# A change to a kernel

A Trainium2 kernel in Tile for eight cores. Each change is traced through the code before it is run; then its result is given, and at the end why.

## The reference

~~~python
import math
import jax, jax.numpy as jnp
from jax import lax
import numpy as np
D_MODEL = 1024
BATCH = 1
SEQ = 1024
DEPTH = 1
DEC_BATCH = 1
DEC_SEQ = 4096
PAST_LEN = 128
HEAD_DIM = 64
N_HEADS = 8
KV_HEADS = 2
GROUP = N_HEADS // KV_HEADS
D_ATTN = N_HEADS * HEAD_DIM
D_KV = KV_HEADS * HEAD_DIM
D_CONV = D_MODEL // 2
CONV_GROUPS = 8
D_MIX = D_ATTN + D_CONV
WINDOW = 128
BLOCK = 128
KEY_SPAN = BLOCK + 2 * WINDOW
CONV_K = 31
CONV_PAD = (CONV_K - 1) // 2
PROJ_WIDTH = D_ATTN + 2 * D_KV + D_ATTN + 2 * D_CONV + D_CONV
SPLITS = (D_ATTN, D_ATTN + D_KV, D_ATTN + 2 * D_KV, 2 * D_ATTN + 2 * D_KV,
          2 * D_ATTN + 2 * D_KV + 2 * D_CONV)
EPS = 1e-6
NEG = -1e30
kernel_name = "hymba_swa_conformer_encoder"
def rms_norm(x, g):
    xf = x.astype(jnp.float32)
    y = xf * lax.rsqrt(jnp.mean(xf * xf, axis=-1, keepdims=True) + EPS)
    return (y * g.astype(jnp.float32)).astype(x.dtype)
def layer_norm(x, g, b):
    xf = x.astype(jnp.float32)
    mu = jnp.mean(xf, axis=-1, keepdims=True)
    var = jnp.mean(jnp.square(xf - mu), axis=-1, keepdims=True)
    y = (xf - mu) * lax.rsqrt(var + EPS)
    return (y * g.astype(jnp.float32) + b.astype(jnp.float32)).astype(x.dtype)
def alibi_slopes(n):
    return jnp.asarray([2.0 ** (-8.0 * (h + 1) / n) for h in range(n)], dtype=jnp.float32)
def windowed_gqa(q, k, v, sink):
    B, L, H, Dh = q.shape
    nblk = L // BLOCK
    qb = q.reshape(B, nblk, BLOCK, KV_HEADS, GROUP, Dh)
    kp = jnp.pad(k, ((0, 0), (WINDOW, WINDOW), (0, 0), (0, 0)))
    vp = jnp.pad(v, ((0, 0), (WINDOW, WINDOW), (0, 0), (0, 0)))
    scale = 1.0 / math.sqrt(Dh)
    slopes = alibi_slopes(N_HEADS).reshape(KV_HEADS, GROUP)[:, :, None, None]
    sk = sink.astype(jnp.float32).reshape(KV_HEADS, GROUP)[:, :, None, None]
    qi_idx = jnp.arange(BLOCK)[:, None]
    kj_idx = jnp.arange(KEY_SPAN)[None, :]
    dist = qi_idx - kj_idx + WINDOW
    adist = jnp.abs(dist)
    bias = -slopes * adist.astype(jnp.float32)
    def one_block(i):
        qi = lax.dynamic_index_in_dim(qb, i, axis=1, keepdims=False)
        ki = lax.dynamic_slice_in_dim(kp, i * BLOCK, KEY_SPAN, axis=1)
        vi = lax.dynamic_slice_in_dim(vp, i * BLOCK, KEY_SPAN, axis=1)
        s = jnp.einsum('bqkgd,bskd->bkgqs', qi, ki,
                       preferred_element_type=jnp.float32) * scale + bias
        key_pos = i * BLOCK - WINDOW + kj_idx
        valid = (adist <= WINDOW) & (key_pos >= 0) & (key_pos < L)
        s = jnp.where(valid, s, NEG)
        m = jnp.maximum(jnp.max(s, axis=-1, keepdims=True), sk)
        p = jnp.exp(s - m)
        denom = jnp.sum(p, axis=-1, keepdims=True) + jnp.exp(sk - m)
        w = (p / denom).astype(v.dtype)
        return jnp.einsum('bkgqs,bskd->bqkgd', w, vi)
    out = lax.map(one_block, jnp.arange(nblk))
    return jnp.transpose(out, (1, 0, 2, 3, 4, 5)).reshape(B, L, H * Dh)
def conformer_conv(u, dw_w, dw_b, ln_g, ln_b):
    val, gate = jnp.split(u, 2, axis=-1)
    h = val * jax.nn.sigmoid(gate)
    h = lax.conv_general_dilated(h, dw_w[:, None, :], window_strides=(1,),
                                 padding=[(CONV_PAD, CONV_PAD)],
                                 dimension_numbers=('NWC', 'WIO', 'NWC'),
                                 feature_group_count=D_CONV) + dw_b
    h = layer_norm(h, ln_g, ln_b)
    return jax.nn.silu(h)
def hybrid_layer(x, norm_g, w_in, sink, dw_w, dw_b, ln_g, ln_b, w_out):
    B, L, _ = x.shape
    h = rms_norm(x, norm_g)
    proj = h @ w_in
    q, k, v, g_attn, u_conv, g_conv = jnp.split(proj, SPLITS, axis=-1)
    q = q.reshape(B, L, N_HEADS, HEAD_DIM)
    k = k.reshape(B, L, KV_HEADS, HEAD_DIM)
    v = v.reshape(B, L, KV_HEADS, HEAD_DIM)
    attn = windowed_gqa(q, k, v, sink)
    conv = conformer_conv(u_conv, dw_w, dw_b, ln_g, ln_b)
    mix = jnp.concatenate([attn * jax.nn.silu(g_attn),
                           conv * jax.nn.silu(g_conv)], axis=-1)
    return x + mix @ w_out
def trunk(x, norm_g, w_in, attn_sink, dw_w, dw_b, conv_ln_g, conv_ln_b, w_out, final_g):
    for l in range(DEPTH):
        x = hybrid_layer(x, norm_g[l], w_in[l], attn_sink[l], dw_w[l], dw_b[l],
                         conv_ln_g[l], conv_ln_b[l], w_out[l])
    return rms_norm(x, final_g)
def setup_float32(seed: int = 0) -> dict:
    key = jax.random.key(0)
    ks = jax.random.split(key, 12)
    f32 = jnp.float32
    x_prompt = jax.random.normal(ks[0], (BATCH, SEQ, D_MODEL), f32)
    x_sample = jax.random.normal(ks[1], (DEC_BATCH, DEC_SEQ, D_MODEL), f32)
    norm_g = 1.0 + 0.02 * jax.random.normal(ks[2], (DEPTH, D_MODEL), f32)
    w_in = jax.random.normal(ks[3], (DEPTH, D_MODEL, PROJ_WIDTH), f32) * D_MODEL ** -0.5
    attn_sink = 0.5 * jax.random.normal(ks[4], (DEPTH, N_HEADS), f32)
    dw_w = jax.random.normal(ks[5], (DEPTH, CONV_K, D_CONV), f32) * CONV_K ** -0.5
    dw_b = 0.02 * jax.random.normal(ks[6], (DEPTH, D_CONV), f32)
    conv_ln_g = 1.0 + 0.02 * jax.random.normal(ks[7], (DEPTH, D_CONV), f32)
    conv_ln_b = 0.02 * jax.random.normal(ks[8], (DEPTH, D_CONV), f32)
    w_out = jax.random.normal(ks[9], (DEPTH, D_MIX, D_MODEL), f32) * D_MIX ** -0.5
    final_g = 1.0 + 0.02 * jax.random.normal(ks[10], (D_MODEL,), f32)
    return {"x_prompt": x_prompt, "x_sample": x_sample, "norm_g": norm_g, "w_in": w_in,
            "attn_sink": attn_sink, "dw_w": dw_w, "dw_b": dw_b, "conv_ln_g": conv_ln_g,
            "conv_ln_b": conv_ln_b, "w_out": w_out, "final_g": final_g}
def reference_float32(x_prompt, x_sample, norm_g, w_in, attn_sink, dw_w, dw_b, conv_ln_g, conv_ln_b,
              w_out, final_g):
    y_prompt = trunk(x_prompt, norm_g, w_in, attn_sink, dw_w, dw_b, conv_ln_g, conv_ln_b,
                     w_out, final_g)
    y_sample = trunk(x_sample, norm_g, w_in, attn_sink, dw_w, dw_b, conv_ln_g, conv_ln_b,
                     w_out, final_g)
    return (y_prompt, y_sample)
_drawn_inputs = setup_float32
def setup_float32(seed=0):
    import zlib
    import numpy as np
    out = dict(_drawn_inputs(seed))
    spreads = {}
    factors = {'norm_g': 6.787,
     'attn_sink': 8.0,
     'dw_b': 18.662,
     'conv_ln_g': 34.932,
     'conv_ln_b': 35.617,
     'final_g': 8.497}
    for name, (base, spread) in spreads.items():
        noise = np.random.default_rng([zlib.crc32(name.encode()), seed]).standard_normal(out[name].shape)
        drawn = base * np.exp(spread * noise) if base else spread * noise
        out[name] = __import__('jax').numpy.asarray(drawn.astype(out[name].dtype))
    for name, factor in factors.items():
        out[name] = (out[name] * factor).astype(out[name].dtype)
    return out
def setup_inputs():
    return {k: jnp.asarray(v).astype(jnp.bfloat16) for k, v in setup_float32(0).items()}
def reference(**inputs):
    out = reference_float32(**{k: v.astype(jnp.float32) for k, v in inputs.items()})
    return jax.tree.map(lambda v: v.astype(jnp.bfloat16), out)
~~~

## The kernel

This version passes the check below. Lines that stand in the diff are not repeated here, as marked.

~~~python
import numpy as np
from concourse import bass, mybir
BF = mybir.dt.bfloat16
F32 = mybir.dt.float32
ACT = mybir.ActivationFunctionType
ALU = mybir.AluOpType
D = 1024
NB = 5
T = NB * 128
EPS = 1e-6
SEG = (0, 544)
PADT = 704
GROUPS = [list(range(8))]
def input_shard_spec():
    ax = ("core_a", "core_b", "hbm")
    return {"x_prompt": (None, ax, None), "x_sample": (None, ax, None)}
def _tables():
    q = np.arange(128)[:, None]
    j = np.arange(384)[None, :]
    dist = np.abs(q - j + 128)
    far = np.where(dist <= 128, dist, 1e33).astype(np.float32)
    stack = (np.arange(128)[:, None] % 32 == np.arange(32)[None, :]).astype(np.float32)
    ident = np.eye(128, dtype=np.float32)
    edge = np.zeros((8, 2), np.float32)
    edge[0, 0] = -1e30
    edge[7, 1] = -1e30
    return ident, far, stack, edge
def kernel(tc, ins, outs):
    nc = tc.nc
    V, G, A, PE, SP = nc.vector, nc.gpsimd, nc.scalar, nc.tensor, nc.sync
    ident_np, far_np, stack_np, edge_np = _tables()
    ident_d = nc.inline_tensor(ident_np, "k_ident")
    far_d = nc.inline_tensor(far_np, "k_far")
    stack_d = nc.inline_tensor(stack_np, "k_stack")
    edge_d = nc.inline_tensor(edge_np, "k_edge")
    w_in = ins["w_in"][0]
    w_out_d = ins["w_out"][0]
# ... lines 38 to 95 stand in the diff
        V.tensor_scalar(hprm[:], prm[:], 0.5, None, ALU.mult)
        sink = a.tile([128, 8], F32, name="sink")
# ... lines 98 to 113 stand in the diff
            V.tensor_scalar(wst[32 * j:32 * j + 32, :, :], dwT[:, :, j::4], 0.5, None, ALU.mult)
# ... lines 115 to 190 stand in the diff
        G.tensor_copy(kv[:, :, 5, :], kvr6[:, bass.ds(pid + 2, 1), :, 2, :].squeeze(1))
        G.tensor_copy(kv[:, :, 8, :], kvr6[:, bass.ds(pid + 2, 1), :, 0, :].squeeze(1))
        her6 = her[:].rearrange("p s (b e t) -> p s b e t", b=4, e=4)
        G.tensor_copy(h2[:, :, 544:559], her6[:, bass.ds(pid, 1), :, 2, 0:15].squeeze(1))
# ... lines 195 to 245 stand in the diff
            den = wk.tile([128, 8], F32, name="den")
            V.tensor_tensor(den[:], es[:], sm[:], ALU.add)
            V.tensor_scalar(den[:], den[:], 0.5, None, ALU.mult)
# ... lines 249 to 336 stand in the diff
            if tb < 4:
                dst = outs[1][0].rearrange("(r b p) f -> b p r f", r=8, b=4)[tb]
# ... lines 339 to 341 stand in the diff
~~~

## The check

Each version is built for the chip and then run in the instruction-level simulator with its race detector on. The run must end, and the outputs must be finite and agree with the reference within bounds. A version can fail by a data race, a semaphore race, a deadlock, NaN or inf, wrong values, a read of memory that it has not written, or a refusal by the build. The simulator fills memory that was never written with NaN and refuses most reads of bytes that still belong to an earlier tile. Tile gives a tile its slot at its first write; tiles of one tag take their slots in the order in which the code first writes them, while other ready work may be reordered; a deadlock over slots is found when the kernel is built.

## Change 1, to the kernel above

~~~diff
--- before.py
+++ after.py
@@ -38,58 +38,108 @@
     pid = nc.partition_id()
     from contextlib import ExitStack
     with ExitStack() as top:
-        keep = top.enter_context(tc.sbuf_pool(name="keep", bufs=1))
-        x = keep.tile([128, NB, D], BF, name="x")
-        mixT = keep.tile([128, 8, T], BF, name="mixT")
-        w_out = keep.tile([128, 8, D], BF, name="w_out")
-        fg = keep.tile([128, D], BF, name="fg")
-        identf = keep.tile([128, 128], F32, name="identf")
-        ident = keep.tile([128, 128], BF, name="ident")
-        mhalf = keep.tile([128, 8], F32, name="mhalf")
+        a = top.enter_context(tc.sbuf_pool(name="a", bufs=1))
+        ov = top.enter_context(tc.sbuf_pool(name="ov", bufs=1))
+        wk = top.enter_context(tc.sbuf_pool(name="wk", bufs=2))
         psum = top.enter_context(tc.psum_pool(name="ps", bufs=2))
-        pA = ExitStack()
-        a = pA.enter_context(tc.sbuf_pool(name="a", bufs=1))
-        ov = pA.enter_context(tc.sbuf_pool(name="ov", bufs=1))
-        wk = pA.enter_context(tc.sbuf_pool(name="wk", bufs=2))
-        SP.dma_start(out=identf[:], in_=ident_d[:, :])
+        x = a.tile([128, NB, D], BF, name="x")
+        mixT = a.tile([128, 8, T], BF, name="mixT")
+        w_out = a.tile([128, 8, D], BF, name="w_out")
+        fg = a.tile([128, D], BF, name="fg")
+        ident = a.tile([128, 128], BF, name="ident")
+        mhalf = a.tile([128, 8], F32, name="mhalf")
+        gate = a.tile([128, 8, T], BF, name="gate")
+        hT = a.tile([128, 8, T], BF, name="hT")
+        qT = a.tile([128, 4, T], BF, name="qT")
+        kv = a.tile([128, 2, 9, 128], BF, name="kv")
+        h2 = a.tile([128, 4, PADT], BF, name="h2")
+        def over(shape, dt, name, offset):
+            return ov.tile(shape, dt, name=name, offset=offset)
+        identf = over([128, 128], F32, "identf", 74752)
+        kvr = over([128, 10, 768], BF, "kvr", 54272)
+        her = over([128, 10, 256], BF, "her", 16384)
+        A.dma_start(out=identf[:], in_=ident_d[:, :])
+        ng = a.tile([128, 8], BF, name="ng")
+        G.dma_start(out=ng[:], in_=ins["norm_g"][0].rearrange("(k p) -> p k", p=128))
         for tb in range(4):
             SP.dma_start(out=x[:, tb, :], in_=ins["x_sample"][0, tb * 128:(tb + 1) * 128, :])
         SP.dma_start(out=x[:, 4, :], in_=ins["x_prompt"][0])
-        cols = {"kv": (512, 256), "u": (1280, 1024), "q": (0, 512), "ga": (768, 512), "gc": (2304, 512)}
         w = {}
-        for name in ("kv", "u", "q", "gc", "ga"):
-            c0, n = cols[name]
-            off = {"u": 0, "kv": 16384, "q": 20480}.get(name)
-            w[name] = (a.tile([128, 8, n], BF, name="w_" + name) if off is None
-                       else ov.tile([128, 8, n], BF, name="w_" + name, offset=off))
-        ng = a.tile([128, 8], BF, name="ng")
-        G.dma_start(out=ng[:], in_=ins["norm_g"][0].rearrange("(k p) -> p k", p=128))
-        for name in ("kv", "u", "q", "gc", "ga"):
-            c0, n = cols[name]
-            for h in range(0, n, 512):
-                m = min(512, n - h)
-                SP.dma_start(out=w[name][:, :, h:h + m],
-                             in_=w_in[:, c0 + h:c0 + h + m].rearrange("(k p) n -> p k n", p=128))
-        far = a.tile([128, 384], F32, name="far")
-        G.dma_start(out=far[:], in_=far_d[:, :])
-        stackf = a.tile([128, 32], F32, name="stackf")
-        G.dma_start(out=stackf[:], in_=stack_d[:, :])
-        edge = a.tile([128, 2], F32, name="edge")
-        G.dma_start(out=edge[:], in_=edge_d[bass.ds(pid, 1), :].broadcast_to([128, 2]))
-        dw = a.tile([32, 512], BF, name="dw")
-        G.memset(dw[:], 0.0)
+        offs = {"kv": (512, 256, 16384), "u": (1280, 1024, 0), "ga": (768, 512, 37888), "q": (0, 512, 21504),
+                "gc": (2304, 512, 46080)}
+        for name, (c0, n, off) in offs.items():
+            w[name] = over([128, 8, n], BF, "w_" + name, off)
+        pieces = [("kv", 0, 256), ("u", 512, 512), ("u", 0, 512), ("ga", 0, 512), ("q", 0, 512), ("gc", 0, 512)]
+        for name, h, m in pieces:
+            c0 = offs[name][0]
+            SP.dma_start(out=w[name][:, :, h:h + m],
+                         in_=w_in[:, c0 + h:c0 + h + m].rearrange("(k p) n -> p k n", p=128))
+        SP.dma_start(out=w_out[:], in_=w_out_d.rearrange("(k p) n -> p k n", p=128))
+        V.memset(mhalf[:], -0.5)
+        for s in (0, 9):
+            V.memset(kvr[:, s, :], 0.0)
+        dw = over([32, 512], BF, "dw", 72704)
+        V.memset(dw[:], 0.0)
+        V.memset(h2[:, :, 542:544], 0.0)
+        V.memset(h2[:, :, 702:704], 0.0)
+        he = a.tile([128, 4, 4, 16], BF, name="he")
+        V.memset(he[:], 0.0)
+        onesm = a.tile([128, 128], BF, name="onesm")
+        V.memset(onesm[:], 1.0 / 512)
+        ones1 = a.tile([128, 128], BF, name="ones1")
+        V.memset(ones1[:], 1.0)
+        V.tensor_copy(ident[:], identf[:])
+        ngf = a.tile([128, 8], F32, name="ngf")
+        V.tensor_copy(ngf[:], ng[:])
+        ss = a.tile([128, NB], F32, name="ss")
+        rr = a.tile([128, NB], F32, name="rr")
+        kp = psum.tile([128, 512], F32, name="kp", tag="s", bufs=3)
+        vp = psum.tile([128, 512], F32, name="vp", tag="s", bufs=3)
+        kvp = psum.tile([128, 2, 128], F32, name="kvp", tag="s", bufs=3)
+        for tb in range(NB):
+            junk = wk.tile([128, D], BF, name="junk", tag="t1")
+            A.activation(junk[:], x[:, tb, :], ACT.Square, scale=1.0 / 32, accum_out=ss[:, tb:tb + 1])
+            V.tensor_scalar(ss[:, tb:tb + 1], ss[:, tb:tb + 1], EPS, None, ALU.add)
+            G.tensor_tensor(rr[:, tb:tb + 1], ss[:, tb:tb + 1], mhalf[:, 0:1], ALU.pow)
+            xn = wk.tile([128, D], BF, name="xn", tag="t2")
+            V.tensor_scalar(xn[:], x[:, tb, :], rr[:, tb:tb + 1], None, ALU.mult)
+            tp = psum.tile([128, 8, 128], BF, name="tp", tag="t")
+            for k in range(8):
+                PE.transpose(tp[:, k, :], xn[:, k * 128:(k + 1) * 128], ident[:])
+            tok = slice(tb * 128, (tb + 1) * 128)
+            V.tensor_tensor(hT[:, :, tok], tp[:], ngf[:].unsqueeze(2).broadcast_to([128, 8, 128]), ALU.mult)
+            ko = kp[:, tok] if tb < 4 else kvp[:, 0, :]
+            vo = vp[:, tok] if tb < 4 else kvp[:, 1, :]
+            for k in range(8):
+                PE.matmul(ko, w["kv"][:, k, 0:128], hT[:, k, tok], start=k == 0, stop=k == 7)
+            for k in range(8):
+                PE.matmul(vo, hT[:, k, tok], w["kv"][:, k, 128:256], start=k == 0, stop=k == 7)
+        A.copy(kv[:, 0, 1:5, :].rearrange("p b t -> p (b t)"), kp[:])
+        A.copy(kv[:, 1, 1:5, :].rearrange("p b t -> p (b t)"), vp[:])
+        A.copy(kv[:, :, 7, :], kvp[:])
+        kve = a.tile([128, 2, 3, 128], BF, name="kve")
+        for e, s in enumerate((7, 4, 1)):
+            V.tensor_copy(kve[:, :, e, :], kv[:, :, s, :])
+        with tc.collective(replica_groups=GROUPS, shared_outs=[kvr[:]], sems=1) as cc:
+            inc = cc.remote_dma_broadcast_einops(kvr[:, 1:9, :], kve[:].rearrange("p a b c -> p (a b c)"),
+                                                 remote_sem=cc.sems[0], repeat="R p f -> S p R f")
+            cc.wait_inc(cc.sems[0], inc, acquire=[kvr[:]])
         G.dma_start(out=dw[0:31, :], in_=ins["dw_w"][0])
         prm = a.tile([128, 3, 4], BF, name="prm")
         for i, nm in enumerate(("dw_b", "conv_ln_g", "conv_ln_b")):
             G.dma_start(out=prm[:, i, :], in_=ins[nm][0].rearrange("(b p) -> p b", p=128))
         sinkb = a.tile([128, 8], BF, name="sinkb")
         G.dma_start(out=sinkb[:], in_=ins["attn_sink"][0:1, :].broadcast_to([128, 8]))
+        stackf = a.tile([128, 32], F32, name="stackf")
+        G.dma_start(out=stackf[:], in_=stack_d[:, :])
+        far = over([128, 384], F32, "far", 69632)
+        G.dma_start(out=far[:], in_=far_d[:, :])
+        edge = a.tile([128, 2], F32, name="edge")
+        G.dma_start(out=edge[:], in_=edge_d[bass.ds(pid, 1), :].broadcast_to([128, 2]))
         G.dma_start(out=fg[:], in_=ins["final_g"][None, :].broadcast_to([128, D]))
-        SP.dma_start(out=w_out[:], in_=w_out_d.rearrange("(k p) n -> p k n", p=128))
-        V.tensor_copy(ident[:], identf[:])
-        G.memset(mhalf[:], -0.5)
-        ngf = a.tile([128, 8], F32, name="ngf")
-        V.tensor_copy(ngf[:], ng[:])
+        wq2 = over([128, 8, 4, 2, 64], BF, "wq2", 29696)
+        for g in range(2):
+            G.tensor_copy(wq2[:, :, :, g, :], w["q"][:, :, g * 256:(g + 1) * 256].rearrange("p k (i n) -> p k i n", i=4))
         prmf = a.tile([128, 3, 4], F32, name="prmf")
         V.tensor_copy(prmf[:], prm[:])
         hprm = a.tile([128, 3, 4], F32, name="hprm")
@@ -98,16 +148,9 @@
         V.tensor_copy(sink[:], sinkb[:])
         nsink = a.tile([128, 8], F32, name="nsink")
         V.tensor_scalar(nsink[:], sinkb[:], -1.0, None, ALU.mult)
-        onesm = a.tile([128, 128], BF, name="onesm")
-        G.memset(onesm[:], 1.0 / 512)
-        ones1 = a.tile([128, 128], BF, name="ones1")
-        G.memset(ones1[:], 1.0)
-        bias = a.tile([128, 8, 384], BF, name="bias")
-        for h in range(8):
-            G.tensor_scalar(bias[:, h, :], far[:], -(2.0 ** -(h + 1)), 0.0, ALU.mult, ALU.add)
         stack = a.tile([128, 32], BF, name="stack")
         V.tensor_copy(stack[:], stackf[:])
-        dwT = a.tile([32, 16, 32], BF, name="dwT")
+        dwT = over([32, 16, 32], BF, "dwT", 73728)
         V.transpose(dwT[:].rearrange("p a b -> p (a b)"), dw[:])
         wst = a.tile([128, 16, 8], BF, name="wst")
         for j in range(4):
@@ -115,76 +158,75 @@
         wc = a.tile([128, 128, 32], BF, name="wc")
         G.tensor_tensor(wc[:], stack[:].unsqueeze(1).broadcast_to([128, 128, 32]),
                         wst[:].rearrange("p a k -> p (a k)").unsqueeze(2).broadcast_to([128, 128, 32]), ALU.mult)
-        hT = a.tile([128, 8, T], BF, name="hT")
-        ss = a.tile([128, NB], F32, name="ss")
-        ms = a.tile([128, NB], F32, name="ms")
-        rr = a.tile([128, NB], F32, name="rr")
-        for tb in range(NB):
-            junk = wk.tile([128, D], BF, name="junk", tag="t1")
-            A.activation(junk[:], x[:, tb, :], ACT.Square, accum_out=ss[:, tb:tb + 1])
-            V.tensor_scalar(ms[:, tb:tb + 1], ss[:, tb:tb + 1], 1.0 / D, EPS, ALU.mult, ALU.add)
-            G.tensor_tensor(rr[:, tb:tb + 1], ms[:, tb:tb + 1], mhalf[:, 0:1], ALU.pow)
-            xn = wk.tile([128, D], BF, name="xn", tag="t2")
-            V.tensor_scalar(xn[:], x[:, tb, :], rr[:, tb:tb + 1], None, ALU.mult)
-            tp = psum.tile([128, 8, 128], BF, name="tp", tag="s")
-            for k in range(8):
-                PE.transpose(tp[:, k, :], xn[:, k * 128:(k + 1) * 128], ident[:])
-            V.tensor_tensor(hT[:, :, tb * 128:(tb + 1) * 128], tp[:],
-                            ngf[:].unsqueeze(2).broadcast_to([128, 8, 128]), ALU.mult)
-        wq2 = ov.tile([128, 8, 4, 2, 64], BF, name="wq2", offset=28672)
-        for g in range(2):
-            G.tensor_copy(wq2[:, :, :, g, :], w["q"][:, :, g * 256:(g + 1) * 256].rearrange("p k (i n) -> p k i n", i=4))
-        def proj(wt, c0):
-            ps = psum.tile([128, T], F32, name="mm", tag="mm")
+        bias = [a.tile([128, 8, 384], BF, name="bias%d" % v) for v in range(4)]
+        def build_bias(v):
+            fv = far
+            if v:
+                fv = over([128, 384], F32, "farv%d" % v, 71168)
+                G.tensor_copy(fv[:], far[:])
+                if v & 1:
+                    G.tensor_scalar(fv[:, 0:128], far[:, 0:128], edge[:, 0:1], 0.0, ALU.add, ALU.add)
+                if v & 2:
+                    G.tensor_scalar(fv[:, 256:384], far[:, 256:384], edge[:, 1:2], 0.0, ALU.add, ALU.add)
+            for h in range(8):
+                G.tensor_scalar(bias[v][:, h, :], fv[:], -(2.0 ** -(h + 1)), 0.0, ALU.mult, ALU.add)
+        build_bias(0)
+        def banks(tags):
+            while True:
+                yield from tags
+        def proj(wt, c0, big, small, wait=None):
             for k in range(8):
                 lhsT = wt[:, k, c0:c0 + 128]
-                PE.matmul(ps[:, 0:512], lhsT, hT[:, k, 0:512], start=k == 0, stop=k == 7)
-                PE.matmul(ps[:, 512:640], lhsT, hT[:, k, 512:640], start=k == 0, stop=k == 7)
-            return ps
-        kv = a.tile([128, 2, 9, 128], BF, name="kv")
-        ps = proj(w["kv"], 0)
-        A.copy(kv[:, 0, 1:5, :], ps[:, 0:512].rearrange("p (b t) -> p b t", b=4))
-        A.copy(kv[:, 0, 7, :], ps[:, 512:640])
-        ps = psum.tile([128, T], F32, name="mm", tag="mm")
-        for tb in range(NB):
-            for k in range(8):
-                PE.matmul(ps[:, tb * 128:(tb + 1) * 128], hT[:, k, tb * 128:(tb + 1) * 128], w["kv"][:, k, 128:256],
-                          start=k == 0, stop=k == 7)
-        A.copy(kv[:, 1, 1:5, :], ps[:, 0:512].rearrange("p (b t) -> p b t", b=4))
-        A.copy(kv[:, 1, 7, :], ps[:, 512:640])
-        kve = a.tile([128, 2, 3, 128], BF, name="kve")
-        for e, s in enumerate((7, 4, 1)):
-            G.tensor_copy(kve[:, :, e, :], kv[:, :, s, :])
-        kvr = a.tile([128, 10, 768], BF, name="kvr")
-        her = a.tile([128, 10, 256], BF, name="her")
+                PE.matmul(big, lhsT, hT[:, k, 0:512], start=k == 0, stop=k == 7)
+                PE.matmul(small, lhsT, hT[:, k, 512:640], start=k == 0, stop=k == 7)
+                yield
+        BUFS = {"m": 2, "p": 1, "s": 3, "t": 2}
+        def bank(tag):
+            return psum.tile([128, 512], F32, name="bk_" + tag, tag=tag, bufs=BUFS[tag])
+        def gates(nm, tags):
+            pp = bank(next(tags) if nm == "ga" else "p")
+            o = 0 if nm == "ga" else 4
+            for i in range(4):
+                pb = bank(next(tags))
+                yield from proj(w[nm], i * 128, pb[:], pp[:, i * 128:(i + 1) * 128])
+                tg = wk.tile([128, 512], BF, name="tg")
+                A.activation(tg[:], pb[:], ACT.Tanh, scale=0.5)
+                V.scalar_tensor_tensor(gate[:, o + i, 0:512], tg[:], 1.0, pb[:], ALU.add, ALU.mult)
+            tg = wk.tile([128, 512], BF, name="tg")
+            A.activation(tg[:], pp[:], ACT.Tanh, scale=0.5)
+            V.scalar_tensor_tensor(gate[:, o:o + 4, 512:640], tg[:].rearrange("p (i t) -> p i t", i=4), 1.0,
+                                   pp[:].rearrange("p (i t) -> p i t", i=4), ALU.add, ALU.mult)
+        def drain(gen):
+            for _ in gen:
+                pass
+        tags = banks(("m", "t", "s"))
+        gpp, vpp = bank("p"), bank("m")
+        for b in range(4):
+            gb, vb = bank("t"), bank("s")
+            drain(proj(w["u"], 512 + b * 128, gb[:], gpp[:, b * 128:(b + 1) * 128]))
+            tg = wk.tile([128, 512], BF, name="tg")
+            A.activation(tg[:], gb[:], ACT.Tanh, scale=0.5)
+            drain(proj(w["u"], b * 128, vb[:], vpp[:, b * 128:(b + 1) * 128]))
+            V.scalar_tensor_tensor(h2[:, b, 15:527], tg[:], 1.0, vb[:], ALU.add, ALU.mult)
+        tg = wk.tile([128, 512], BF, name="tg")
+        A.activation(tg[:], gpp[:], ACT.Tanh, scale=0.5)
+        V.scalar_tensor_tensor(h2[:, :, 559:687], tg[:].rearrange("p (i t) -> p i t", i=4), 1.0,
+                               vpp[:].rearrange("p (i t) -> p i t", i=4), ALU.add, ALU.mult)
+        for e, o in enumerate((559, 15, 687 - 15, 527 - 15)):
+            V.tensor_copy(he[:, :, e, 0:15], h2[:, :, o:o + 15])
         for s in (0, 9):
-            G.memset(kvr[:, s, :], 0.0)
-            G.memset(her[:, s, :], 0.0)
-        with tc.collective(replica_groups=GROUPS, shared_outs=[kvr[:]], sems=1) as cc:
-            inc = cc.remote_dma_broadcast_einops(kvr[:, 1:9, :], kve[:].rearrange("p a b c -> p (a b c)"),
-                                                 remote_sem=cc.sems[0], repeat="R p f -> S p R f")
-            cc.wait_inc(cc.sems[0], inc, acquire=[kvr[:]])
-        h2 = a.tile([128, 4, PADT], BF, name="h2")
-        G.memset(h2[:], 0.0)
-        he = a.tile([128, 4, 4, 16], BF, name="he")
-        G.memset(he[:], 0.0)
-        for b in range(4):
-            gp = proj(w["u"], 512 + b * 128)
-            tg = wk.tile([128, T], BF, name="tg")
-            A.activation(tg[:], gp[:], ACT.Tanh, scale=0.5)
-            vp = proj(w["u"], b * 128)
-            V.scalar_tensor_tensor(h2[:, b, 15:527], tg[:, 0:512], 1.0, vp[:, 0:512], ALU.add, ALU.mult)
-            V.scalar_tensor_tensor(h2[:, b, 559:687], tg[:, 512:640], 1.0, vp[:, 512:640], ALU.add, ALU.mult)
-        for e, o in enumerate((559, 15, 687 - 15, 527 - 15)):
-            G.tensor_copy(he[:, :, e, 0:15], h2[:, :, o:o + 15])
+            V.memset(her[:, s, :], 0.0)
         with tc.collective(replica_groups=GROUPS, shared_outs=[her[:]], sems=1) as cc:
             inc = cc.remote_dma_broadcast_einops(her[:, 1:9, :], he[:].rearrange("p a b c -> p (a b c)"),
                                                  remote_sem=cc.sems[0], repeat="R p f -> S p R f")
             cc.wait_inc(cc.sems[0], inc, acquire=[her[:]])
-        qT = a.tile([128, 4, T], BF, name="qT")
+        drain(gates("ga", tags))
+        qp = bank("p")
         for i in range(4):
-            ps = proj(wq2[:].rearrange("p k i g n -> p k (i g n)"), i * 128)
-            A.mul(qT[:, i, :], ps[:], 0.125)
+            qb = bank(next(tags))
+            drain(proj(wq2[:].rearrange("p k i g n -> p k (i g n)"), i * 128, qb[:], qp[:, i * 128:(i + 1) * 128]))
+            A.mul(qT[:, i, 0:512], qb[:], 0.125)
+        A.mul(qT[:, :, 512:640], qp[:].rearrange("p (i t) -> p i t", i=4), 0.125)
         kvr6 = kvr[:].rearrange("p s (a e t) -> p s a e t", a=2, e=3)
         G.tensor_copy(kv[:, :, 0, :], kvr6[:, bass.ds(pid, 1), :, 1, :].squeeze(1))
         G.tensor_copy(kv[:, :, 6, :], kvr6[:, bass.ds(pid, 1), :, 0, :].squeeze(1))
@@ -195,51 +237,59 @@
         G.tensor_copy(h2[:, :, 0:15], her6[:, bass.ds(pid, 1), :, 3, 0:15].squeeze(1))
         G.tensor_copy(h2[:, :, 687:702], her6[:, bass.ds(pid + 2, 1), :, 0, 0:15].squeeze(1))
         G.tensor_copy(h2[:, :, 527:542], her6[:, bass.ds(pid + 2, 1), :, 1, 0:15].squeeze(1))
-        gate = a.tile([128, 8, T], BF, name="gate")
-        def gates(nm, i):
-            ps = proj(w[nm], i * 128)
-            tg = wk.tile([128, T], BF, name="tg")
-            A.activation(tg[:], ps[:], ACT.Tanh, scale=0.5)
-            V.scalar_tensor_tensor(gate[:, (0 if nm == "ga" else 4) + i, :], tg[:], 1.0, ps[:], ALU.add, ALU.mult)
-        def attention(tb):
-            if tb in (0, 3, 4):
-                bt = wk.tile([128, 8, 384], BF, name="bt")
-                G.tensor_copy(bt[:], bias[:])
-                if tb in (0, 4):
-                    G.tensor_scalar(bt[:, :, 0:128], bias[:, :, 0:128], edge[:, 0:1], 0.0, ALU.add, ALU.add)
-                if tb in (3, 4):
-                    G.tensor_scalar(bt[:, :, 256:384], bias[:, :, 256:384], edge[:, 1:2], 0.0, ALU.add, ALU.add)
-            else:
-                bt = bias
+        st = over([128, 4, 4, PADT], BF, "st", 0)
+        for q in range(4):
+            for j in range(4):
+                SP.dma_start(out=st[32 * j:32 * j + 32, :, q, 0:PADT - 3],
+                              in_=h2[32 * q:32 * q + 32, :, j:j + PADT - 3])
+        for v in (1, 2, 3):
+            build_bias(v)
+        bias_of = (bias[1], bias[0], bias[0], bias[2], bias[3])
+        def attention(tb, fill):
+            bt = bias_of[tb]
             s0 = tb if tb < 4 else 6
+            tok = slice(tb * 128, (tb + 1) * 128)
             nm_ = wk.tile([128, 8], F32, name="nm_")
             sm = wk.tile([128, 8], F32, name="sm")
-            pv = psum.tile([128, 8, 64], F32, name="pv", tag="pv", bufs=1)
-            for i in range(4):
-                ptp = psum.tile([128, 2, 3, 128], BF, name="ptp", tag="pt", bufs=1)
-                sps = []
+            av = wk.tile([128, 8, 64], F32, name="av", bufs=1)
+            def scores(i):
+                ps = []
                 for g in range(2):
-                    sp_ = psum.tile([128, 384], F32, name="sp_", tag="s")
-                    PE.matmul(sp_[:], qT[64 * g:64 * g + 64, i, tb * 128:(tb + 1) * 128],
+                    sp_ = psum.tile([128, 384], F32, name="sp_", tag="s", bufs=3)
+                    PE.matmul(sp_[:], qT[64 * g:64 * g + 64, i, tok],
                               kv[64 * g:64 * g + 64, 0, s0:s0 + 3, :].rearrange("p a t -> p (a t)"),
                               start=True, stop=True)
-                    sps.append(sp_)
+                    ps.append(sp_)
+                out = []
                 for g in range(2):
                     h = 4 * g + i
-                    sp_ = sps[g]
-                    V.tensor_tensor_reduce(sp_[:], sp_[:], bt[:, h, :], -1.0, nsink[:, h:h + 1],
+                    V.tensor_tensor_reduce(ps[g][:], ps[g][:], bt[:, h, :], -1.0, nsink[:, h:h + 1],
                                            ALU.add, ALU.min, nm_[:, h:h + 1])
                     p = wk.tile([128, 384], BF, name="p", bufs=4)
-                    A.activation(p[:], sp_[:], ACT.Exp, bias=nm_[:, h:h + 1], scale=-1.0, accum_out=sm[:, h:h + 1])
+                    A.activation(p[:], ps[g][:], ACT.Exp, bias=nm_[:, h:h + 1], scale=-1.0, accum_out=sm[:, h:h + 1])
+                    out.append(p)
+                return out
+            nxt = scores(0)
+            yield fill
+            for i in range(4):
+                cur = nxt
+                if i < 3:
+                    nxt = scores(i + 1)
+                yield fill
+                ptv = psum.tile([128, 512], F32, name="ptv", tag="t", bufs=2)
+                pt = ptv[:].bitcast(BF)
+                for g in range(2):
                     for kb in range(3):
-                        PE.transpose(ptp[:, g, kb, :], p[:, kb * 128:(kb + 1) * 128], ident[:])
+                        c = (g * 3 + kb) * 128
+                        PE.transpose(pt[:, c:c + 128], cur[g][:, kb * 128:(kb + 1) * 128], ident[:])
                 pts = wk.tile([128, 2, 3, 128], BF, name="pts")
-                V.tensor_copy(pts[:], ptp[:])
+                (V.tensor_copy if i % 2 else A.copy)(pts[:].rearrange("p g k t -> p (g k t)"), pt[:, 0:768])
+                yield fill
                 for g in range(2):
-                    h = 4 * g + i
                     for kb in range(3):
-                        PE.matmul(pv[:, h, :], pts[:, g, kb, :], kv[:, 1, s0 + kb, 64 * g:64 * g + 64],
-                                  start=kb == 0, stop=kb == 2)
+                        PE.matmul(ptv[:, 384 + 64 * g:448 + 64 * g], pts[:, g, kb, :],
+                                  kv[:, 1, s0 + kb, 64 * g:64 * g + 64], start=kb == 0, stop=kb == 2)
+                A.copy(av[:, i::4, :], ptv[:, 384:512].rearrange("p (g d) -> p g d", g=2))
             es = wk.tile([128, 8], F32, name="es")
             V.tensor_tensor(es[:], nm_[:], sink[:], ALU.add)
             A.activation(es[:], es[:], ACT.Exp)
@@ -249,88 +299,94 @@
             rd = wk.tile([128, 8], F32, name="rd")
             V.reciprocal(rd[:], den[:])
             ao = wk.tile([128, 8, 64], BF, name="ao")
-            V.tensor_tensor(ao[:], pv[:], rd[:].unsqueeze(2).broadcast_to([128, 8, 64]), ALU.mult)
-            aoT = psum.tile([128, 4, 128], BF, name="aoT", tag="pt", bufs=1)
+            G.tensor_tensor(ao[:], av[:], rd[:].unsqueeze(2).broadcast_to([128, 8, 64]), ALU.mult)
+            yield 2 * fill
+            aoT = psum.tile([128, 4, 128], BF, name="aoT", tag="t", bufs=2)
             for i in range(4):
                 PE.transpose(aoT[:, i, :], ao[:].rearrange("p h d -> p (h d)")[:, i * 128:(i + 1) * 128], ident[:])
-            V.tensor_tensor(mixT[:, 0:4, tb * 128:(tb + 1) * 128], aoT[:],
-                            gate[:, 0:4, tb * 128:(tb + 1) * 128], ALU.mult)
-        for i in range(4):
-            gates("ga", i)
-        attention(1)
-        attention(2)
-        sts = [ov.tile([128, 4, PADT], BF, name="st%d" % b, offset=5632 * b) for b in range(4)]
-        for b in range(4):
-            for j in range(4):
-                for q in range(4):
-                    SP.dma_start(out=sts[b][32 * j:32 * j + 32, q, 0:PADT - 3],
-                                 in_=h2[32 * q:32 * q + 32, b, j:j + PADT - 3])
-        hc = a.tile([128, 4, T], BF, name="hc")
-        for b in range(4):
-            ps = psum.tile([128, T], F32, name="mm", tag="mm")
-            for k in range(8):
-                for q in range(4):
-                    PE.matmul(ps[32 * q:32 * q + 32, 0:512], wc[:, (4 * b + q) * 8 + k, :],
-                              sts[b][:, q, 4 * k:4 * k + 512], start=k == 0, stop=k == 7, tile_position=(0, 32 * q))
-                for q in range(4):
-                    PE.matmul(ps[32 * q:32 * q + 32, 512:640], wc[:, (4 * b + q) * 8 + k, :],
-                              sts[b][:, q, 544 + 4 * k:544 + 4 * k + 128], start=k == 0, stop=k == 7,
-                              tile_position=(0, 32 * q))
-            A.activation(hc[:, b, :], ps[:], ACT.Identity, bias=prmf[:, 0, b:b + 1])
-        for i in range(4):
-            gates("gc", i)
-        mean = psum.tile([128, T], F32, name="mm", tag="mm")
-        for b in range(4):
-            PE.matmul(mean[:, 0:512], onesm[:], hc[:, b, 0:512], start=b == 0, stop=b == 3)
-            PE.matmul(mean[:, 512:640], onesm[:], hc[:, b, 512:640], start=b == 0, stop=b == 3)
-        sq = ov.tile([128, 4, T], BF, name="sq", offset=28672)
-        for b in range(4):
-            V.tensor_tensor(hc[:, b, :], hc[:, b, :], mean[:], ALU.subtract)
-            G.tensor_tensor(sq[:, b, :], hc[:, b, :], hc[:, b, :], ALU.mult)
-        var = psum.tile([128, NB], F32, name="var", tag="mm")
-        for tb in range(NB):
+            V.tensor_tensor(mixT[:, 0:4, tok], aoT[:], gate[:, 0:4, tok], ALU.mult)
+        hc = over([128, 4, T], BF, "hc", 69632)
+        def conv():
+            pp = bank("p")
             for b in range(4):
-                PE.matmul(var[:, tb:tb + 1], sq[:, b, tb * 128:(tb + 1) * 128], onesm[:, 0:1], start=b == 0, stop=b == 3)
-        ve = a.tile([128, NB], F32, name="ve")
-        V.tensor_scalar(ve[:], var[:], EPS, None, ALU.add)
-        rs = a.tile([128, NB], F32, name="rs")
-        G.tensor_tensor(rs[:], ve[:], mhalf[:, 0:NB], ALU.pow)
-        rb = psum.tile([128, T], F32, name="mm", tag="mm")
-        for tb in range(NB):
-            dg = wk.tile([128, 128], BF, name="dg")
-            V.tensor_scalar(dg[:], ident[:], rs[:, tb:tb + 1], None, ALU.mult)
-            PE.matmul(rb[:, tb * 128:(tb + 1) * 128], ones1[:], dg[:], start=True, stop=True)
+                pb = bank("m")
+                for k in range(8):
+                    for q in range(4):
+                        PE.matmul(pb[32 * q:32 * q + 32, :], wc[:, (4 * b + q) * 8 + k, :],
+                                  st[:, b, q, 4 * k:4 * k + 512], start=k == 0, stop=k == 7, tile_position=(0, 32 * q))
+                    for q in range(4):
+                        PE.matmul(pp[32 * q:32 * q + 32, b * 128:(b + 1) * 128], wc[:, (4 * b + q) * 8 + k, :],
+                                  st[:, b, q, 544 + 4 * k:544 + 4 * k + 128], start=k == 0, stop=k == 7,
+                                  tile_position=(0, 32 * q))
+                    if k % 2:
+                        yield
+                A.activation(hc[:, b, 0:512], pb[:], ACT.Identity, bias=prmf[:, 0, b:b + 1])
+                A.activation(hc[:, b, 512:640], pp[:, b * 128:(b + 1) * 128], ACT.Identity, bias=prmf[:, 0, b:b + 1])
         rbs = a.tile([128, T], BF, name="rbs")
-        A.copy(rbs[:], rb[:])
-        for b in range(4):
-            z0 = wk.tile([128, T], BF, name="z0", tag="t1")
-            V.tensor_tensor(z0[:], hc[:, b, :], rbs[:], ALU.mult)
-            tz = wk.tile([128, T], BF, name="tz", tag="t2")
-            A.activation(tz[:], z0[:], ACT.Tanh, scale=hprm[:, 1, b:b + 1], bias=hprm[:, 2, b:b + 1])
-            V.tensor_scalar(z0[:], z0[:], prmf[:, 1, b:b + 1], prmf[:, 2, b:b + 1], ALU.mult, ALU.add)
-            V.tensor_tensor(z0[:], z0[:], gate[:, 4 + b, :], ALU.mult)
-            V.scalar_tensor_tensor(mixT[:, 4 + b, :], tz[:], 1.0, z0[:], ALU.add, ALU.mult)
-        attention(0)
-        attention(3)
-        attention(4)
-        pA.close()
-        bp = top.enter_context(tc.sbuf_pool(name="b", bufs=2))
-        for tb in range(NB):
-            every = bp.tile([128, 8, D], BF, name="every", bufs=5)
-            ps = psum.tile([128, D], F32, name="mm", tag="mm")
-            for k in range(8):
-                for n in range(2):
-                    PE.matmul(ps[:, n * 512:(n + 1) * 512], mixT[:, k, tb * 128:(tb + 1) * 128],
-                              w_out[:, k, n * 512:(n + 1) * 512], start=k == 0, stop=k == 7)
-            y = bp.tile([128, D], F32, name="y")
-            V.scalar_tensor_tensor(y[:], ps[:], 0.25, x[:, tb, :], ALU.mult, ALU.add)
-            junk2 = bp.tile([128, D], BF, name="junk2")
-            s2 = bp.tile([128, 3], F32, name="s2")
-            A.activation(junk2[:], y[:], ACT.Square, accum_out=s2[:, 0:1])
-            V.tensor_scalar(s2[:, 1:2], s2[:, 0:1], 1.0 / D, EPS, ALU.mult, ALU.add)
-            G.tensor_tensor(s2[:, 2:3], s2[:, 1:2], mhalf[:, 0:1], ALU.pow)
-            o = bp.tile([128, D], BF, name="o")
-            V.scalar_tensor_tensor(o[:], y[:], s2[:, 2:3], fg[:], ALU.mult, ALU.mult)
+        def conv_norm():
+            mb, mp = bank("m"), bank("t")
+            for b in range(4):
+                PE.matmul(mb[:], onesm[:], hc[:, b, 0:512], start=b == 0, stop=b == 3)
+                PE.matmul(mp[:, 0:128], onesm[:], hc[:, b, 512:640], start=b == 0, stop=b == 3)
+            yield
+            V.tensor_tensor(hc[:, :, 512:640], hc[:, :, 512:640], mp[:, 0:128].unsqueeze(1).broadcast_to([128, 4, 128]),
+                            ALU.subtract)
+            sq = over([128, 4, T], BF, "sq", 33792)
+            for b in range(4):
+                V.tensor_tensor(hc[:, b, 0:512], hc[:, b, 0:512], mb[:], ALU.subtract)
+                (A.activation(sq[:, b, :], hc[:, b, :], ACT.Square) if b % 2 == 0 else
+                 G.tensor_tensor(sq[:, b, :], hc[:, b, :], hc[:, b, :], ALU.mult))
+                for _ in range(4):
+                    yield
+            var = bank("t")
+            for tb in range(NB):
+                for b in range(4):
+                    PE.matmul(var[:, tb:tb + 1], sq[:, b, tb * 128:(tb + 1) * 128], onesm[:, 0:1],
+                              start=b == 0, stop=b == 3)
+            ve = a.tile([128, NB], F32, name="ve")
+            V.tensor_scalar(ve[:], var[:, 0:NB], EPS, None, ALU.add)
+            rs = a.tile([128, NB], F32, name="rs")
+            G.tensor_tensor(rs[:], ve[:], mhalf[:, 0:NB], ALU.pow)
+            for _ in range(6):
+                yield
+            rb, rp = bank("m"), bank("t")
+            for tb in range(NB):
+                dg = wk.tile([128, 128], BF, name="dg")
+                V.tensor_scalar(dg[:], ident[:], rs[:, tb:tb + 1], None, ALU.mult)
+                PE.matmul(rb[:, tb * 128:(tb + 1) * 128] if tb < 4 else rp[:, 0:128], ones1[:], dg[:], start=True, stop=True)
+            A.copy(rbs[:, 0:512], rb[:])
+            A.copy(rbs[:, 512:640], rp[:, 0:128])
+        def conv_out():
+            for b in range(4):
+                z0 = wk.tile([128, T], BF, name="z0", tag="t1")
+                V.tensor_tensor(z0[:], hc[:, b, :], rbs[:], ALU.mult)
+                tz = wk.tile([128, T], BF, name="tz", tag="t2")
+                A.activation(tz[:], z0[:], ACT.Tanh, scale=hprm[:, 1, b:b + 1], bias=hprm[:, 2, b:b + 1])
+                V.tensor_scalar(z0[:], z0[:], prmf[:, 1, b:b + 1], prmf[:, 2, b:b + 1], ALU.mult, ALU.add)
+                V.tensor_tensor(z0[:], z0[:], gate[:, 4 + b, :], ALU.mult)
+                V.scalar_tensor_tensor(mixT[:, 4 + b, :], tz[:], 1.0, z0[:], ALU.add, ALU.mult)
+        ev = {1: (37888, "e0"), 2: (0, "e1"), 0: (16384, "e2"), 3: (37888, "e3"), 4: (0, "e4")}
+        cnt = [0]
+        def output(tb):
+            n_ = cnt[0] % 2
+            cnt[0] += 1
+            every = over([128, 8, D], BF, ev[tb][1], ev[tb][0])
+            y = over([128, D], F32, "y%d" % tb, 54272 + 4096 * n_)
+            o = over([128, D], BF, "o%d" % tb, 62464 + 2048 * n_)
+            s2 = wk.tile([128, 4], F32, name="s2")
+            for n in range(2):
+                ps = bank("m")
+                for k in range(8):
+                    PE.matmul(ps[:], mixT[:, k, tb * 128:(tb + 1) * 128], w_out[:, k, n * 512:(n + 1) * 512],
+                              start=k == 0, stop=k == 7)
+                    yield
+                half = slice(n * 512, (n + 1) * 512)
+                V.scalar_tensor_tensor(y[:, half], ps[:], 0.25, x[:, tb, half], ALU.mult, ALU.add)
+                junk = wk.tile([128, 512], BF, name="junk2")
+                A.activation(junk[:], y[:, half], ACT.Square, scale=1.0 / 32, accum_out=s2[:, n:n + 1])
+            V.tensor_scalar(s2[:, 2:3], s2[:, 0:1], s2[:, 1:2], EPS, ALU.add, ALU.add)
+            G.tensor_tensor(s2[:, 3:4], s2[:, 2:3], mhalf[:, 0:1], ALU.pow)
+            V.scalar_tensor_tensor(o[:], y[:], s2[:, 3:4], fg[:], ALU.mult, ALU.mult)
             with tc.collective(replica_groups=GROUPS, shared_outs=[every[:]], sems=1) as cc:
                 inc = cc.remote_dma_broadcast_einops(every[:], o[:], remote_sem=cc.sems[0], repeat="R p f -> S p R f")
                 cc.wait_inc(cc.sems[0], inc, acquire=[every[:]])
@@ -339,3 +395,36 @@
             else:
                 dst = outs[0][0].rearrange("(r p) f -> p r f", r=8)
             SP.dma_start(out=dst, in_=every[:])
+        def mix(main, filler):
+            for n in main:
+                for _ in range(n):
+                    next(filler, None)
+        def both(g1, g2):
+            live = [g1, g2]
+            while live:
+                for g in list(live):
+                    if next(g, live) is live:
+                        live.remove(g)
+                    else:
+                        yield 1
+        def seq(*gens):
+            for g in gens:
+                for _ in g:
+                    yield 1
+        f = seq(conv())
+        mix(attention(1, 1), f)
+        drain(f)
+        f = both(conv_norm(), gates("gc", banks(("m",))))
+        mix(attention(2, 2), f)
+        drain(f)
+        conv_out()
+        f = seq(output(1), output(2))
+        mix(attention(0, 2), f)
+        drain(f)
+        f = seq(output(0))
+        mix(attention(3, 1), f)
+        drain(f)
+        f = seq(output(3))
+        mix(attention(4, 1), f)
+        drain(f)
+        drain(output(4))
~~~

### Trace

1. Hunk list.
 - Pools: `keep` and `b` go; all sits in `a`, `ov` and `wk`, with byte offsets through `over`.
 - Load hunk: `identf`, `kvr`, `her`, weights, `dw`, `far`, `wq2` and `dwT` become overlays; kv projection moves into the norm loop with `kp`, `vp`, `kvp` (tag "s").
 - Bias hunk: four tables `bias0..3` from `build_bias`, replacing `bt`.
 - Projections: single-bank tiles with tags m2, p1, s3, t2.
 - `st`: one overlay tile.
 - Attention, conv, norm and output become generators, interleaved by `mix` and `both`; `every`, `y`, `o`, `hc`, `sq` are overlays.

2. Space: does it fit? Pool `a`: `x`, `mixT`, `gate`, `hT` 40960; `w_out` 16384; `fg` 2048; `qT` 5120; `kv` 4608; `h2` 5632; `kve` 1536; `wc` 8192; biases 24576; `rbs` 1280; small tiles about 2240 with 32-byte rounding. That is 112576. `ov` ends at `identf`, 74752 + 512 = 75264. `wk`: t1 and t2 8192, tg 2048, p 3072, `av` 2048, pts 3072, ao 2048, junk2 2048, dg 512, statistics 384: 23424. The total is 211264. The Trainium skill's SBUF page leaves about 208 KiB usable. It fits by about 1,500 bytes.

3. Overlays: does any tile's first write precede the last use of one beneath it in code order?
 - `her` 16384–21504 lies over `w_kv` 16384–20480; its memset comes after the kv matmuls.
 - `st` 0–22528 lies over `w_u`, `her` and the head of `w_q` 21504–29696; `wq2` is copied and the `her` reads are issued before the st DMAs.
 - `hc` 69632–74752 lies over `far`, `farv`, `dw`, `dwT`; `build_bias(3)` and the transpose come before `conv()`.
 - `sq` 33792–38912 lies over `wq2` and `w_ga`; both are used up by the time q is projected.
 - `every` for tb 1 at 37888–54272 lies over `w_ga`, `w_gc`, `sq`; `drain(f)` ends gates and norm first. tb 2 at 0 follows conv; tb 0 at 16384–32768 follows st, w_q and wq2; tb 3 and 4 reuse 37888 and 0 after earlier outputs.
 - `y` and `o` 54272–66560 lie over `kvr`, whose last read is the halo copy.
 No code-order inversion is found.

4. PSUM: 2+1+3+2 = 8 banks, each tile 2 KiB at most (`tp` is 8·128·2 = 2048). In gates "ga", `pp` takes m and the pb tiles take t, s, m, t; at most two m tiles are live. During `both`, `mb` and pb0 hold m; pb1 needs one released, and both releases are evacuations that need no later PE work. In attention, a `ptv` (t) is live across a fill, with at most one of `mp`, `var`, `rp` beside it. `p` has four buffers: cur two, nxt two; trip i=1 needs p0 and p1, already transposed at i=0. No slot cycle closes.

5. Accumulation flags. In `proj`, the small quarters run one after another in `pp`, each with its own start after the previous quarter's stop; a start clears bits and not data, as the skill's PSUM page says. `kvp` does the same for k and v. In `conv`, q selects different 32-partition quadrants, so interleaved groups do not clear each other. In `ptv`, bf16 transposes fill bytes 0–1535; the PV groups take fp32 columns 384–511, one group complete before the next. No partial sum is lost.

6. Unwritten bytes in `h2`, whose full memset is gone: columns 0:15 halo, 15:527 body, 527:542 halo, 542:544 zero, 544:559 halo, 559:687 body, 687:702 halo, 702:704 zero. All are covered before the st DMAs, the last of which reads to column 703 at j=3. conv reads st up to 544+28+128 = 700, within the 701 written. `he` and the edge slots of `kvr` and `her` are zeroed.

7. Bias tables: does the edge mask keep its sign? Formerly `bias` was far times −2^-(h+1), and afterwards edge was added: `G.tensor_scalar(bt[:, :, 0:128], bias[:, :, 0:128], edge[:, 0:1], 0.0, ALU.add, ALU.add)`. With `edge[0, 0] = -1e30` this gave −1e30 for an absent key.
 Now `G.tensor_scalar(fv[:, 0:128], far[:, 0:128], edge[:, 0:1], ...)` adds edge to the distance, and then `bias[v][:, h, :]` is `fv` times `-(2.0 ** -(h + 1))`.
 Core 0, v=1, h=0, q=0, j=0: far = 128, plus −1e30 is −1e30, times −0.5 is +5e29. For h=7 it is about +3.9e27. Far entries of 1e33 become 9.99e32 and stay masked. Is `edge_np` flipped elsewhere? `_tables` is printed, and the first hunk starts at line 38, below it. It is still −1e30.

8. Follow it through attention(0) on core 0. Row q has absent keys j = q..127 within the window, so at least one per row. Key and value slots are zeros, from the memset of `kvr[:, 0, :]`. The reduce forms −(s + bias) ≈ −5e29 and takes the minimum, so nm_ ≈ −5e29. Exp of −1·(−5e29) + (−5e29) = 0 gives p = 1 for absent keys and 0 for every real one. `es` = exp(−5e29 + sink) = 0. den = 0.5·(128 − q), at least 0.5, so the reciprocal is finite. PV is 1 times zero values: attention is 0 for all 128 rows and all heads.
 The right edge is alike: on core 7, j = 256..q+256 always includes one absent key, so tb 3 with `bias[2]` is also zeroed. For tb 4, `bias[3]` does it on cores 0 and 7. On cores 1 to 6 edge is 0 and the tables are right.

9. Is the damage visible? Two of 32 sample blocks and two of eight prompt blocks lose attention altogether. With norm_g scaled by 6.787, values and gates have spread near 7, so gated attention is roughly 33 against a conv branch of roughly 120 (gain near 35). The affected rows shift by about a quarter, well beyond bf16 rounding.

10. Remaining places. Mean through `scale=1.0 / 32` squared is 1/1024, correct; `s2` sums two halves. `A.copy(av[:, i::4, :])` writes heads i and 4+i, matching h = 4g+i. GpSimd's new `ao` product uses SBUF operands `av` and `rd` only, so the PSUM ban is respected. The exact bound of the check is not printed.

11. Weighing: no race, cycle, missing write or space refusal was found. The reversed edge mask is certain on every schedule and gives finite, wrong attention in the boundary blocks. The forecast is wrong values.

Verdict before the run: it gives wrong values (chance of passing: 4 in 100).

### Result

The version gave wrong values.

~~~text
AssertionError: relative error 1.377726e-01 > 2e-2
assert 0.13777257523134895 < 0.02
~~~

## Trying a fix

Steps 7 and 8 found this fault: the error 1.377726e-01 against 2e-2 fits `edge` added to `far` ahead of the negative factor. A repair must make the term positive there; `_tables` does so for both edges, and `build_bias` is its only reader.

~~~diff
--- before.py
+++ after.py
@@ -23,6 +23,6 @@
     ident = np.eye(128, dtype=np.float32)
     edge = np.zeros((8, 2), np.float32)
-    edge[0, 0] = -1e30
-    edge[7, 1] = -1e30
+    edge[0, 0] = 1e30
+    edge[7, 1] = 1e30
     return ident, far, stack, edge
 def kernel(tc, ins, outs):
~~~

Absent keys get distance about 1e30, hence a bias between -5e29 and -3.9e27, and their exponential is 0 for every head. The 1e33 entries stay finite and masked, and cores 1 to 6 still add 0. No instruction, tile or byte count changes, so no race or space risk is added. The remaining risk is a smaller value error hidden behind 0.138, which the walk through slots and columns does not suggest. Chance of passing: 93 in 100.

The patched version passed the check.

The run confirms that the sign of the two edge values was the fault; the patched version passed, though it was not run on a chip. The patch cures it and gives up nothing of the change: the four bias tables, overlays and interleaving stay. The two values were edited together, so neither is proven alone. Subtracting `edge` in both edge lines of `build_bias` would be another place to mend.

## Why change 1 failed

The rule comes from the code: the edge penalty must reach the score negative. Before the change these lines were protected by their order: `edge` was added to `bias` after the slope multiply, so its sign went through no further factor. In the patched version the positive value passes through `-(2.0 ** -(h + 1))` and comes out negative. A chip would be harmed by the failing version too, since the code itself asks for this arithmetic; it was not run there.

The trace in hindsight. Step 7 decided it by following the edge constant through the negative slope multiply, and step 8 carried it correctly to zeroed attention, with its count of 128 − q absent keys at the left edge. Step 1 is wrong in a detail: it says that the weights and `wq2` become overlays, but the kv, u and q weights and `wq2` already lay in `ov` at offsets, and only the ga and gc weights moved there. The byte total of 211264 recounts exactly, as do the overlay ranges and the `h2` columns.

Step 9 rested on estimated spreads, so its shift of about a quarter was a guess; the measured error confirms only that the bound is exceeded. The patched version differs from the failing one only in the two edge values, which settles the doubts on space, slots, overlays and accumulation in steps 2 to 6 as far as the check goes, not for a chip. The trace named no second fault, and the run showed none.

To carry over. When a mask constant is moved from after a multiply to before it, check its sign and size through that multiply, and follow the boundary blocks of the first and last core with real numbers.
